# A change to a kernel

A Trainium2 kernel in raw Bass. Each change is traced through the code before it is run; then its result is given, and at the end why.

## The inputs

From the reference program:

~~~python
D_MODEL = 1024
BATCH = 1
SEQ = 512
DEPTH = 2
GRID_W = 64
CTX_LEN = 256
HEAD_DIM = 64
A_HEADS = D_MODEL // 128
A_KV_HEADS = A_HEADS // 4
A_GROUP = A_HEADS // A_KV_HEADS
B_HEADS = D_MODEL // 256
B_VDIM = 2 * HEAD_DIM
A_WIDTH = A_HEADS * HEAD_DIM
B_WIDTH = B_HEADS * B_VDIM
D_MIX = A_WIDTH + B_WIDTH
A_Q = A_HEADS * HEAD_DIM
A_KV = A_KV_HEADS * HEAD_DIM
B_QK = B_HEADS * 2 * HEAD_DIM
B_V = B_HEADS * B_VDIM
COL_SIZES = (A_Q, A_KV, A_KV, B_QK, B_QK, B_V)
D_IN = sum(COL_SIZES)
D_FF = ((8 * D_MODEL // 3 + 127) // 128) * 128
CONV_W = 3
Q_BLOCK = 128
ROPE_THETA = 10000.0
EPS = 1e-6
kernel_name = "hybrid_gqa_diffattn_convffn_dit"
_drawn_inputs = setup_inputs
def setup_inputs(seed: int = 0) -> dict:
    key = jax.random.key(seed)
    ks = jax.random.split(key, 24)
    f32 = jnp.float32
    nrm = lambda k, shape, s: jax.random.normal(k, shape, f32) * s
    return {
        "x": nrm(ks[0], (BATCH, SEQ, D_MODEL), 1.0),
        "c": nrm(ks[1], (BATCH, D_MODEL), 1.0),
        "ctx": nrm(ks[2], (BATCH, CTX_LEN, D_MODEL), 1.0),
        "c_ctx": nrm(ks[3], (D_MODEL,), 1.0),
        "w_ada": nrm(ks[4], (DEPTH, D_MODEL, 6 * D_MODEL), 0.3 * D_MODEL ** -0.5),
        "b_ada": nrm(ks[5], (DEPTH, 6 * D_MODEL), 0.02),
        "g_attn": 1.0 + nrm(ks[6], (DEPTH, D_MODEL), 0.02),
        "w_in": nrm(ks[7], (DEPTH, D_MODEL, D_IN), D_MODEL ** -0.5),
        "g_qa": 1.0 + nrm(ks[8], (DEPTH, HEAD_DIM), 0.02),
        "g_ka": 1.0 + nrm(ks[9], (DEPTH, HEAD_DIM), 0.02),
        "lam_q1": nrm(ks[10], (DEPTH, HEAD_DIM), 0.1),
        "lam_k1": nrm(ks[11], (DEPTH, HEAD_DIM), 0.1),
        "lam_q2": nrm(ks[12], (DEPTH, HEAD_DIM), 0.1),
        "lam_k2": nrm(ks[13], (DEPTH, HEAD_DIM), 0.1),
        "g_sub": 1.0 + nrm(ks[14], (DEPTH, B_VDIM), 0.02),
        "w_o": nrm(ks[15], (DEPTH, D_MIX, D_MODEL), D_MIX ** -0.5),
        "g_ffn": 1.0 + nrm(ks[16], (DEPTH, D_MODEL), 0.02),
        "w_up": nrm(ks[17], (DEPTH, D_MODEL, 2 * D_FF), D_MODEL ** -0.5),
        "conv_w": nrm(ks[18], (DEPTH, CONV_W, 2 * D_FF), CONV_W ** -0.5),
        "conv_b": nrm(ks[19], (DEPTH, 2 * D_FF), 0.02),
        "w_down": nrm(ks[20], (DEPTH, D_FF, D_MODEL), D_FF ** -0.5),
        "g_final": 1.0 + nrm(ks[21], (D_MODEL,), 0.02),
    }
def setup_inputs(seed=0):
    import zlib
    import numpy as np
    out = dict(_drawn_inputs(seed))
    spreads = {}
    factors = {'g_attn': 8.0,
     'g_qa': 8.0,
     'g_ka': 8.0,
     'lam_q1': 8.0,
     'lam_k1': 8.0,
     'lam_q2': 4.483,
     'lam_k2': 3.747,
     'g_sub': 8.0,
     'g_ffn': 8.0,
     'conv_b': 8.0,
     'g_final': 2.742}
    for name, (base, spread) in spreads.items():
        noise = np.random.default_rng([zlib.crc32(name.encode()), seed]).standard_normal(out[name].shape)
        drawn = base * np.exp(spread * noise) if base else spread * noise
        out[name] = __import__('jax').numpy.asarray(drawn.astype(out[name].dtype))
    for name, factor in factors.items():
        out[name] = (out[name] * factor).astype(out[name].dtype)
    return out
~~~

## The kernel

This version passes the check below. Parts that the changes do not touch are left out, as marked.

~~~python
import math
from contextlib import ExitStack
import concourse.bass as bass
from concourse import mybir
D = 1024
DEPTH = 2
SEQ, CTX = 512, 256
TOK = SEQ + CTX
GRID_W = 64
P = 128
HD = 64
KT = D // P
# ... lines 13 to 24 left out
RAW, RING = 2, 4
# ... lines 26 to 50 left out
def in_unit(l, p, c):
    return unit0(l) + (2 * p + c) * IN_UNITS
# ... lines 53 to 60 left out
    after = [[] for _ in range(IN_UNITS + 1)]
    if prev and prev["p"] == 0:
        xs = [(prev, x) for x in prev["tiles"]]
        after[2], after[3] = xs[:1], xs[1:3]
        if ch["p"] == 1:
            older = prev["prev"]
            after[0] = [(older, x) for x in older["tiles"][3:]]
# ... lines 68 to 70 left out
            after[u] = [(prev, x) for x in prev["tiles"][2 * u - 2:2 * u]]
# ... lines 72 to 80 left out
def chunk_plan():
    plan = []
    for l in range(DEPTH):
        last = l == DEPTH - 1
        for p in range(3):
            for c in range(2):
                ch = dict(l=l, p=p, c=c, q=len(plan), unit=in_unit(l, p, c), tiles=[])
                for t in range(TOK // P):
                    full = not (last and t >= SEQ // P)
                    if p == 0:
                        maps = [(0, 2, "k", 8), (4, 2, "q", 0)] if c == 0 else [(0, 6, "q", 2)]
                        v = (2, 2) if c == 0 else None
                    else:
                        maps = [(0, 4, "k", 4), (4, 2, "q", 0)] if c == 0 else [(0, 2, "q", 2)]
                        v = (2, 4) if c == 1 else None
                    cols = (0, CHUNK)
                    if not full:
                        maps = [m for m in maps if m[2] == "k"]
# ... lines 99 to 104 left out
                    ch["tiles"].append(dict(t=t, maps=maps, v=v, cols=cols))
# ... lines 106 to 110 left out
        for x in ch["tiles"]:
# ... lines 112 to 131 left out
def attention_plan(chunks):
    phases = []
    sid = tid = item_id = 0
    buf_user = {}
    for l in range(DEPTH):
        for p in range(3):
# ... lines 138 to 166 left out
            order = []
            tiles = chunks[6 * l + 5]["tiles"] if p == 2 else []
            first = items[0]["S"]
# ... lines 170 to 174 left out
            for i, it in enumerate(items):
# ... lines 176 to 185 left out
                rest = [("S", s) for x in items[n_front:upto] for s in x["S"]]
                n_front = max(n_front, min(upto, len(items)))
                per_t = -(-len(rest) // LEADS)
                for kind, x in back:
                    if kind == "T":
                        order += rest[:per_t]
                        rest = rest[per_t:]
                    order.append((kind, x))
                order += rest
            phases.append(dict(l=l, p=p, items=items, order=order))
    return phases
def backbone(nc, x_in, cc_in, small_in, lam_in, ada_in, w_in, out, x_spill):
# ... lines 198 to 202 left out
    phases = attention_plan(chunks)
    def chunk_of(l, p, c):
        return chunks[6 * l + 2 * p + c]
    def phase_of(l, p):
        return phases[3 * l + p]
    base = -(-nc.sbuf_base // 64) * 64
    KB = 1024
    R_X = base
    R_H = R_X + 35 * KB
    R_QKV = R_H + 48 * KB
    R_O = R_QKV + 48 * KB
    R_W = R_O + 24 * KB
    R_TAB = R_W + 40 * KB
    R_SMALL = R_TAB + 4 * KB
    at = [R_SMALL]
    def place(name, shape, dt, offset):
        return nc.alloc_sbuf_tensor_at(name, shape, dt, offset=offset)
# ... lines 220 to 226 left out
    x_sb = place("x_sb", [P, KT, TOK], f32, R_X)
    p_sb = place("p_sb", [P, PROBS, TOK], f32, R_X)
    ptmp = place("ptmp", [P, TOK], f32, R_X + 24 * KB)
    pt_at = [R_X + 27 * KB, R_X + 31 * KB, R_TAB]
    pt_hi = [place(f"pt_hi{i}", [P, SEQ], f32r, pt_at[i]) for i in range(TURNS)]
    pt_lo = [place(f"pt_lo{i}", [P, SEQ], f32r, pt_at[i] + 2 * KB) for i in range(TURNS)]
    raw = place("raw", [P, 6, CHUNK], f32, R_X)
    raw_01 = place("raw_01", [P, 6, CHUNK], f32, R_O)
    raw_10 = place("raw_10", [P, 6, CHUNK], f32, R_O + 12 * KB)
    raw_20 = place("raw_20", [P, 4, CHUNK], f32, R_O + 18 * KB)
    raw_20c = place("raw_20c", [P, 2, CHUNK], f32, R_TAB)
    rawsq = place("rawsq", [P, 6, CHUNK], f32, R_X + 9 * KB)
    split = place("split", [P, 2, 10, 2, HD], f32, R_X + 18 * KB)
    rope1 = place("rope1", [P, 6, HD], f32, R_X + 28 * KB)
    rope2 = place("rope2", [P, 6, HD], f32, R_X + 28 * KB + 1536)
    roped = place("roped", [P, 2, 6, HD], f32, R_X + 31 * KB)
    c_bc = place("c_bc", [P, 2, D], f32, R_X + 24 * KB)
    sqsum = place("sqsum", [P, TOK], f32, R_X + 32 * KB)
    h_hi = place("h_hi", [P, KT, TOK], f32r, R_H)
    h_lo = place("h_lo", [P, KT, TOK], f32r, R_H + 24 * KB)
    y_sb = place("y_sb", [P, KT, SEQ], f32, R_H)
    osq = place("osq", [P, 2, TOK], f32, R_H)
    dgo = place("dgo", [P, 4, P], f32, R_H + 6 * KB)
    qk = place("qk", [P, 12, TOK], f32r, R_QKV)
    v_hi = place("v_hi", [P, 6, 256], f32r, R_QKV + 36 * KB)
    v_lo = place("v_lo", [P, 6, 256], f32r, R_QKV + 42 * KB)
    oh = place("oh", [P, KT, TOK], f32r, R_QKV)
    ol = place("ol", [P, KT, TOK], f32r, R_QKV + 24 * KB)
    a_hi = place("a_hi", [P, 8, TOK], f32r, R_QKV)
    a_lo = place("a_lo", [P, 8, TOK], f32r, R_QKV + 24 * KB)
    o_sb = place("o_sb", [P, KT, TOK], f32, R_O)
    conv_g = place("conv_g", [P, TOK], f32, R_O)
    conv_v = place("conv_v", [P, TOK], f32, R_O + 3 * KB)
    sqt = place("sqt", [P, 2, TOK], f32, R_O)
    ht = place("ht", [P, 2, TOK], f32, R_O + 6 * KB)
    ada_first = place("ada_first", [P, FIRST_ADA, D], f32, R_H)
# ... lines 263 to 268 stand in the diff
    lamv = place("lamv", [P, DEPTH, 4, HD], f32, R_O)
    w_raw = place("w_raw", [P, RAW, UNIT], f32, R_W)
    w_hi = place("w_hi", [P, RING, UNIT], f32r, R_W + 8 * KB)
    w_lo = place("w_lo", [P, RING, UNIT], f32r, R_W + 24 * KB)
    tabs = place("tabs", [P, 4, 4, HD], f32, R_TAB)
    sm = small("sm", [P, S_END])
# ... lines 275 to 282 left out
    nlam = small("nlam", [P, DEPTH])
# ... lines 284 to 288 left out
    rs = small("rs", [P, 8])
    ri = small("ri", [P, 8])
    rl = small("rl", [P, 8])
    n_sd = small("n_sd", [P, 24])
    n_r = small("n_r", [P, 24])
    assert at[0] <= nc.sbuf_usable_end, (at[0], nc.sbuf_usable_end)
    raw_21 = place("raw_21", [P, 6, CHUNK], f32, R_H)
    split_21 = place("split_21", [P, 2, 10, 2, HD], f32, R_H + 24 * KB)
    rope1_21 = place("rope1_21", [P, 6, HD], f32, R_H + 34 * KB)
    rope2_21 = place("rope2_21", [P, 6, HD], f32, R_H + 34 * KB + 1536)
    roped_21 = place("roped_21", [P, 2, 6, HD], f32, R_H + 37 * KB)
# ... lines 300 to 307 stand in the diff
        if (ch["p"], ch["c"]) == (1, 0):
            return raw_10[:, t, :]
        if (ch["p"], ch["c"]) == (2, 0):
            return raw_20[:, t, :] if t < 4 else raw_20c[:, t - 4, :]
        if (ch["p"], ch["c"]) == (2, 1):
            return raw_21[:, t, :]
# ... lines 314 to 317 left out
    with ctx:
        ps = ctx.enter_context(nc.psum_tensor("ps", [P, 8, 512], f32))
# ... lines 320 to 324 left out
        c_ready = sem("c_ready")
        ada_loaded = [sem("ada_loaded0"), sem("ada_loaded1")]
        first_ada_loaded = [sem(f"first_ada_loaded{i}") for i in range(FIRST_ADA // ADA_GROUP)]
        ada_used = sem("ada_used")
# ... lines 329 to 339 left out
        split_lo_done = sem("split_lo_done")
# ... lines 341 to 346 left out
        exp_done = sem("exp_done")
        recip_done = sem("recip_done")
        scaled_done = sem("scaled_done")
        probs_done = sem("probs_done")
# ... lines 351 to 400 left out
        def wait_unit(e, c, i=0):
            l, r = divmod(c, LAYER_UNITS)
            done_in = l * 6 + min(r, 6 * IN_UNITS) // IN_UNITS
            if r < 6 * IN_UNITS and r % IN_UNITS == IN_UNITS - 1:
                e.wait_ge(acc_done, chunks[l * 6 + r // IN_UNITS]["tiles"][-1]["acc"] + 1)
# ... lines 406 to 413 left out
        def norm_counts(j):
            tiles = sum(n_tiles(g) for g in norms[:j])
            hs = sum(len(g) * KT for g in norms[:j])
            return tiles, hs
# ... lines 418 to 420 left out
        def stat_tiles(s):
            kind, j = s
            return 4 * n_tiles(token_groups(j)) if kind == "sub" else n_tiles(norms[j])
        def stat_index(s):
            return stat_order.index(s)
        def stat_base(s):
# ... lines 427 to 432 stand in the diff
            def load_unit(c, i=0, first=False):
                if not first:
                    sp.wait_ge(w_lo_done, 4 * i + (c - RAW + 1))
                n = unit_width(c)
                sp.dma_start(w_raw[:, c % RAW, 0:n], w_in[4 * i + c, :, 0:n]).then_inc(w_loaded[c % RAW], 16)
# ... lines 438 to 445 stand in the diff
            def units(a, b):
                for c, d in unit_runs(a, b):
                    with sp.Fori(0, (d - c) // RING) as i:
                        for j in range(RING):
                            load_unit(c + j, i)
            load_c()
            sp.dma_start(sm[:, :], small_in).then_inc(small_loaded, 16)
            sp.dma_start(lamv[:, :, :, :].rearrange("p l a k -> p (l a k)"), lam_in).then_inc(small_loaded, 16)
            for g in range(FIRST_ADA // ADA_GROUP):
                a = slice(g * ADA_GROUP, (g + 1) * ADA_GROUP)
                sp.dma_start(ada_first[:, a, :], ada_in[a, :, :].rearrange("a p k -> p a k")) \
                    .then_inc(first_ada_loaded[g], 16)
            sp.dma_start(x_sb[:, :, :], x_in).then_inc(x_loaded, 16)
            for n in range(RING):
                load_unit(n, first=n < RAW)
            a = FIRST_ADA
            for j in range(2):
                load_ada(a + j, first=True)
            for j in range(RING):
                load_unit(RING + j)
# ... lines 466 to 482 stand in the diff
            def load_mid(g):
                b = slice(g * ADA_GROUP, (g + 1) * ADA_GROUP)
                a = slice(MID_ADA + g * ADA_GROUP, MID_ADA + (g + 1) * ADA_GROUP)
                sp.dma_start(ada_first[:, b, :], ada_in[a, :, :].rearrange("a p k -> p a k")) \
                    .then_inc(first_ada_loaded[g], 16)
            for g in range((MID_END - MID_ADA) // ADA_GROUP):
                load_mid(g)
                if g:
                    load_unit(wo_unit(0) + RING + g - 1)
            for d in range(g, KT):
                load_unit(wo_unit(0) + RING + d)
            a = 5 * KT
            for part, n in enumerate(PARTS):
                u = up_unit(0, part) + RING
                with sp.Fori(0, n // 2) as i:
                    for j in (0, 2):
                        for unit in (u + j, u + j + 1):
                            load_unit(unit, i)
                        for tile in (a + j, a + j + 1):
                            load_ada(tile, i)
# ... lines 503 to 506 left out
                else:
                    for j in range(KT):
                        load_unit(u + j)
                        if part == 0 or j % 2 == 0:
                            load_ada(a)
# ... lines 512 to 515 left out
        def _(pool):
# ... lines 517 to 528 left out
            done = RING
            for l in range(DEPTH):
                for at_step, (what, p, *c) in enumerate(LAYER_STEPS):
                    if what == "project":
                        if LAYER_STEPS[at_step + 1][0] == "attend":
                            upto = in_unit(l, p, c[0]) + IN_UNITS + RING
                            units(done, upto)
# ... lines 536 to 569 stand in the diff
                for k, (bank, col) in enumerate(pieces):
                    g = stat_base(s) + cols + k
                    dg = dgo if s[0] == "sub" else dgn
                    pe.wait_ge(diag_done, g + 1)
                    nc.tensor.matmul(ps[:, bank, col:col + P], ones, dg[:, (cols + k) % 4, :],
                                     start=True, stop=True).then_inc(spread_done, 1)
            def norm_stats(j):
# ... lines 577 to 583 left out
            def three(out, lhs, rhs, first, last):
                (lh, ll), (rh, rl_) = lhs, rhs
                nc.tensor.matmul(out, lh, rh, start=first, stop=False)
                nc.tensor.matmul(out, lh, rl_, start=False, stop=False)
                return nc.tensor.matmul(out, ll, rh, start=False, stop=last)
            def turn_tile(ch, x, last_item=None):
# ... lines 590 to 592 left out
                pe.wait_ge(split_lo_done, x["his"])
# ... lines 594 to 605 left out
            def project(l, p, c):
                ch = chunk_of(l, p, c)
# ... lines 608 to 610 left out
                for u in range(IN_UNITS):
# ... lines 612 to 616 left out
                    for x in ch["tiles"]:
                        t = x["t"]
                        if u == 0:
                            if last_item is not None:
                                if t == 0:
                                    pe.wait_ge(exp_done, last_item["S"][-1]["sid"] + 1)
                                elif t == 4:
                                    pe.wait_ge(pt_lo_done, last_item["T"][-1]["tid"] + 1)
                            elif prev:
                                pe.wait_ge(acc_copied, [y["acc"] for y in prev["tiles"] if y["t"] <= t][-1] + 1)
                        c0, c1 = x["cols"]
                        for kk in range(UNIT_K):
                            k = UNIT_K * u + kk
                            tok = slice(t * P, (t + 1) * P)
                            col = slice(kk * CHUNK + c0, kk * CHUNK + c1)
# ... lines 632 to 641 left out
            def attend(l, p):
                ph = phase_of(l, p)
                a, b = chunk_of(l, p, 0), chunk_of(l, p, 1)
                stored = [x["groups"][-1][0] + 1 for x in a["tiles"] + b["tiles"] if "tile" in x]
                stored_a = [x["groups"][-1][0] + 1 for x in a["tiles"] if "tile" in x]
                v_all = [x["vn"] + 1 for ch in (a, b) for x in ch["tiles"] if x["v"]][-1]
                pe.wait_ge(qk_stored, stored_a[-1])
                left = b if p == 2 else chunk_of(l, p + 1, 0)
                pe.wait_ge(acc_copied, left["tiles"][-1]["acc"] + 1)
                complete = False
                for kind, s in ph["order"]:
# ... lines 653 to 661 left out
                    if kind == "S":
                        sid, m = s["sid"], s["m"]
# ... lines 664 to 667 left out
                        if sid >= 2:
                            pe.wait_ge(exp_done, sid - 1)
                        lhs = qk[:, qs, s["q"] * P:(s["q"] + 1) * P]
                        k0 = it["k0"]
                        while k0 < it["k1"]:
                            k1 = min(k0 + 512, it["k1"])
                            at0 = k0 - it["k0"]
                            dst = ps[:, 2 * (sid % 2) + at0 // 512, 0:k1 - k0]
# ... lines 676 to 765 left out
            for l in range(DEPTH):
# ... lines 767 to 772 left out
                first = wo_unit(l)
# ... lines 774 to 797 left out
        def _(act):
            A = nc.scalar.activation
            step = Steps(act, act_step)
# ... lines 801 to 815 left out
            def norm_hi(j):
# ... lines 817 to 820 left out
                stats_sd(("norm", j), n_tiles(groups), D, j)
# ... lines 822 to 829 left out
            def square_x(d, j, groups, i=0):
                T = groups[-1][1]
                n = KT * j + d
                if not (isinstance(i, int) and n < 2):
                    act.wait_ge(sqsum_done, 4 * i + (n - 1))
                A(sqt[:, d % 2, 0:T], x_sb[:, 4 * i + d, 0:T], ACT.Square).then_inc(sq_done, 1)
            def tile_hi(ch, x):
                if x["v"]:
                    s0, n = x["v"]
                    act.wait_ge(acc_copied, x["acc"] + 1)
                    if n == 2:
                        src = raw_of(ch, x["t"])[:, s0 * HD:(s0 + 2) * HD].rearrange("p (k d) -> p k d", k=2) \
                            .unsqueeze(2).broadcast_to([P, 2, 2, HD])
                        dst = v_hi[:, x["t"], :].rearrange("p (k a d) -> p k a d", k=2, a=2)
                    else:
                        src = raw_of(ch, x["t"])[:, s0 * HD:(s0 + n) * HD]
                        dst = v_hi[:, x["t"], :]
                    A(dst, src, ACT.Copy).then_inc(v_hi_done, 1)
# ... lines 848 to 855 left out
                for s0, n, kind, _ in x["maps"]:
# ... lines 857 to 860 left out
                    else:
                        dst = split[:, i, b:b + 2 * n:2, :, :].bitcast(f32r)
                        ins = A(dst, u.unsqueeze(2).broadcast_to([P, n, 2, HD]), ACT.Copy)
# ... lines 864 to 869 left out
                      ps[:, 6 + g % 2, 0:m * P].rearrange("p (m t) -> p m t", m=m), ACT.Copy).then_inc(qk_stored, 1)
            tiles = [x for ch in chunks for x in ch["tiles"] if "tile" in x]
            for n, x in enumerate(tiles):
                if n >= 2:
                    x["prev2"] = tiles[n - 2]["groups"][-1][0] + 1
            def chunk_copies(ch):
# ... lines 876 to 881 stand in the diff
                    A(raw_of(ch, x["t"])[:, c0:c1], ps[:, x["t"], c0:c1], ACT.Copy).then_inc(acc_copied, 1)
                if p == 0:
                    full = [x for x in ch["tiles"] if x["cols"][1] == CHUNK]
                    act.wait_ge(acc_copied, ch["tiles"][-1]["acc"] + 1)
                    n = len(full)
                    buf = raw_01 if c else raw
                    ins = A(rawsq[:, 0:n, :], buf[:, 0:n, :], ACT.Square)
                    if n < len(ch["tiles"]):
                        ins = A(rawsq[:, n:, 0:256], buf[:, n:6, 0:256], ACT.Square)
                    ins.then_inc(raw_squared, 1)
            def head_sd_step(ch):
                if ch["p"] == 0:
                    k = 2 * ch["l"] + ch["c"]
                    act.wait_ge(head_ss_done, k + 1)
                    n = 36 if len(ch["tiles"]) == 6 else 24
# ... lines 897 to 903 left out
            def store_last(xs):
                for _, x in xs[-1:]:
                    tile_store(x)
            def project(l, p, c):
                ch = chunk_of(l, p, c)
                prev = ch["prev"]
# ... lines 910 to 916 stand in the diff
                    turn_tiles(xs)
                    if u == IN_UNITS - 1:
                        store_last(xs)
                        chunk_copies(ch)
                        unit_hi(n + RING)
                    else:
# ... lines 923 to 928 left out
            def attend(l, p):
                waiting = []
                def exponentials(s):
                    it, sid, m = s["item"], s["sid"], s["m"]
                    k = it["k1"] - it["k0"]
                    act.wait_ge(bias_done, sid + 1)
                    if m == 0:
                        dst = p_sb[:, it["slots"][s["qi"]], 0:k]
# ... lines 937 to 939 left out
                    else:
                        dst = ptmp[:, 0:k]
                        if comb_no[sid] > 1:
                            act.wait_ge(probs_done, comb_no[sid] - 1)
                    src = ps[:, 2 * (sid % 2):2 * (sid % 2) + 2, :].rearrange("p a b -> p (a b)")[:, 0:k]
                    A(dst, src, ACT.Exp, bias=nb[:, sid % 8:sid % 8 + 1],
                      accum_out=rs[:, sid % 8:sid % 8 + 1]).then_inc(exp_done, 1)
                for kind, s in phase_of(l, p)["order"]:
                    if kind == "split":
                        while waiting:
                            exponentials(waiting.pop(0))
                        tile_hi(chunk_of(l, p, 1), s)
# ... lines 952 to 955 left out
                    it = s["item"]
                    if kind == "S":
# ... lines 958 to 960 left out
                    elif kind == "T":
                        if s["j"] == 0:
                            while waiting and waiting[0]["item"] is it:
# ... lines 964 to 969 left out
                        A(pt_hi[s["buf"]][:, 0:nq], ps[:, 4 + tid % TURNS, 0:nq], ACT.Copy).then_inc(pt_hi_done, 1)
                        while waiting:
                            exponentials(waiting.pop(0))
                    elif s["j"] == len(it["T"]) - 1:
# ... lines 974 to 977 left out
                        if p == 0:
                            r = slice(HD * (it["h"] % 2), HD * (it["h"] % 2) + HD)
# ... lines 980 to 984 left out
            A(c_bc[:, :, :], c_bc[:, :, :], ACT.Silu).then_inc(c_ready, 1)
# ... lines 986 to 993 left out
            for l in range(DEPTH):
# ... lines 995 to 1020 left out
                if l == 0:
                    act.wait_ge(c_loaded, 48)
                    A(c_bc[:, :, :], c_bc[:, :, :], ACT.Silu).then_inc(c_ready, 1)
# ... lines 1024 to 1028 left out
                for part, n in enumerate(PARTS):
                    pair0 = l * FF_TILES + sum(PARTS[:part])
                    A(act_scrap[:, :], sm[:, 0:1], ACT.Silu)
                    def pairs(i, part=part, pair0=pair0, groups=groups, T=T, l=l):
                        for half in range(2):
                            for gv, buf in enumerate((conv_g, conv_v)):
# ... lines 1035 to 1038 left out
                                for g, (t0, t1) in enumerate(groups):
                                    ins = A(buf[:, t0:t1], ps[:, 2 * (c % 4) + g, 0:t1 - t0], ACT.Identity,
# ... lines 1041 to 1048 left out
                    step.loop(n // 2, 0, pairs)
# ... lines 1050 to 1062 left out
                    act.wait_ge(x_spilled, 16)
            for k in range(KT):
                act.wait_ge(y_done, k + 1)
                act.dma_start(out[:, k, :], y_sb[:, k, :]).then_inc(stored, 16)
            act.wait_ge(stored, 16 * KT)
        @block.vector
        def _(dve):
# ... lines 1070 to 1075 stand in the diff
                elif isinstance(i, int) and MID_ADA <= c < MID_END:
                    dve.wait_ge(first_ada_loaded[(c - MID_ADA) // ADA_GROUP], 32)
                    w = ada_first[:, c - MID_ADA, :]
# ... lines 1079 to 1086 stand in the diff
                    ins = V.tensor_tensor_reduce(junk[:, :], w, silu_c[:, s, :], 1.0, 0.0, ALU.mult, ALU.add,
                                                 dst(s))
                    if s == streams - 1:
                        ins.then_inc(ada_used, 1)
                    else:
                        step(ins)
            def ada_straight(a, b, streams=2):
                for c in range(a, b):
                    ada_tile(c, streams, 0, lambda s: mod[:, s, c:c + 1])
            def add_bias(a, b, streams=2):
                dve.wait_ge(ada_used, b)
                for s in range(streams):
                    step(V.tensor_tensor(mod[:, s, a:b], mod[:, s, a:b], sm[:, S_BADA + a:S_BADA + b], ALU.add))
            def norm_gains(gs, scale_at, gain, streams=2):
                for s in range(streams):
                    step(V.scalar_tensor_tensor(gs[:, s, :], mod[:, s, scale_at:scale_at + KT], 1.0,
                                                sm[:, gain:gain + KT], ALU.add, ALU.mult))
            cos = sm[:, S_COS:S_COS + 4 * HD].rearrange("p (t d) -> p t d", t=4)
            sin = sm[:, S_SIN:S_SIN + 4 * HD].rearrange("p (t d) -> p t d", t=4)
            def rope_tables(l):
                for n, col in enumerate((S_GQ, S_GK)):
                    g = sm[:, col + l * HD:col + (l + 1) * HD]
                    step(V.tensor_tensor(tabs[:, 2 * n, :, :], cos, g.unsqueeze(1).broadcast_to([P, 4, HD]), ALU.mult))
                    gv = g.rearrange("p (a b d) -> p a b d", a=2, b=2)
                    for t in range(4):
                        sv = sm[:, S_SIN + t * HD:S_SIN + (t + 1) * HD].rearrange("p (a b d) -> p a b d", a=2, b=2)
                        ov = tabs[:, 2 * n + 1, t, :].rearrange("p (a b d) -> p a b d", a=2, b=2)
                        for b in range(2):
                            step(V.tensor_tensor(ov[:, :, b, :], sv[:, :, b, :], gv[:, :, 1 - b, :], ALU.mult))
            def stats_scales(s, cols, banks_of):
                no = stat_index(s) + 1
                dve.wait_ge(sd_done, no)
                step(V.reciprocal(n_r[:, 0:cols], n_sd[:, 0:cols]))
            def diag(s, k):
# ... lines 1121 to 1124 left out
                V.tensor_scalar(dg[:, k % 4, :], ident, n_r[:, k:k + 1], None, ALU.mult).then_inc(diag_done, 1)
            def add_squares(d, j, groups, i=0):
                T = groups[-1][1]
                dve.wait_ge(sq_done, 4 * i + (KT * j + d + 1))
                if not (isinstance(i, int) and d == 0):
# ... lines 1130 to 1133 left out
            def norm(j):
# ... lines 1135 to 1151 left out
                for k in range(KT):
                    for g, (t0, t1) in enumerate(groups):
                        scale = sm[:, S_GFIN + k:S_GFIN + k + 1] if final else gs[:, g, k:k + 1]
                        if final:
                            dst, done = y_sb[:, k, t0:t1], y_done
                        else:
                            dst, done = ht[:, k % 2, t0:t1], ht_done
                            if k >= 2:
                                dve.wait_ge(h_lo_done, hs + (k - 2) * len(groups) + g + 1)
                        V.scalar_tensor_tensor(dst, x_sb[:, k, t0:t1], scale, ps[:, 6 + g, 0:t1 - t0],
                                               ALU.mult, ALU.mult).then_inc(done, 1)
# ... lines 1163 to 1171 left out
                nt = len(ch["tiles"])
                rows = [(0, nt, 0, 6)] if ch["tiles"][-1]["cols"][1] == CHUNK else [(0, 4, 0, 6), (4, 6, 0, 4)]
# ... lines 1174 to 1184 left out
            def rope_tile(ch, x):
# ... lines 1186 to 1189 left out
                if x["tile"] >= 2:
                    dve.wait_ge(split_lo_done, x["prev2_his"])
                p = ch["p"]
                last = len(x["maps"]) - 1
                for n, (s0, m, kind, _) in enumerate(x["maps"]):
# ... lines 1195 to 1198 left out
                    dst = roped[:, i, s0:s0 + m, :]
                    if t >= SEQ // P:
                        if p == 0:
                            col = (S_GQ if kind == "q" else S_GK) + ch["l"] * HD
                            ins = V.tensor_tensor(dst, src, sm[:, col:col + HD].unsqueeze(1).broadcast_to([P, m, HD]),
                                                  ALU.mult)
                        else:
                            ins = V.tensor_copy(dst, src)
                    else:
# ... lines 1208 to 1213 left out
                        step.mark(V.tensor_tensor(r1, src, ct.unsqueeze(1).broadcast_to([P, m, HD]), ALU.mult))
# ... lines 1215 to 1217 left out
                        for b in range(2):
                            step.mark(V.tensor_tensor(ov[:, :, :, b, :], sv[:, :, :, 1 - b, :],
                                                      tv[:, :, b, :].unsqueeze(1).broadcast_to([P, m, 2, 16]),
                                                      ALU.mult))
                        step.wait()
                        ins = V.tensor_tensor(dst, r1, rope2[:, s0:s0 + m, :], ALU.add)
                    if n == last:
                        ins.then_inc(rope_done, 1)
                    else:
                        step.mark(ins)
            def tile_lo(ch, x):
# ... lines 1229 to 1231 left out
                for n, (s0, m, kind, _) in enumerate(x["maps"]):
                    dve.wait_ge(split_hi_done, x["his"] - len(x["maps"]) + n + 1)
                    u = roped[:, i, s0:s0 + m, :]
                    if kind == "q":
                        ins = V.scalar_tensor_tensor(split[:, i, b:b + m, 1, :], u, SCALE, split[:, i, b:b + m, 0, :],
                                                     ALU.mult, ALU.subtract)
                        b += m
                    else:
                        ins = V.tensor_tensor(split[:, i, b + 1:b + 2 * m:2, :, :],
                                              u.unsqueeze(2).broadcast_to([P, m, 2, HD]),
                                              split[:, i, b:b + 2 * m:2, :, :], ALU.subtract)
                        b += 2 * m
                    ins.then_inc(split_lo_done, 1)
# ... lines 1245 to 1258 left out
            tiles = [x for ch in chunks for x in ch["tiles"] if "tile" in x]
            for n, x in enumerate(tiles):
                if n >= 2:
                    x["prev2_his"] = tiles[n - 2]["his"]
            def turn_chunk(ch):
# ... lines 1264 to 1267 left out
                for x in ch["tiles"]:
# ... lines 1269 to 1274 left out
                    before = x if "tile" in x else None
                    if x["v"]:
                        values_lo(ch, x)
                if before:
                    tile_lo(ch, before)
            def project(l, p, c):
                ch = chunk_of(l, p, c)
# ... lines 1282 to 1296 stand in the diff
                    k = it["k1"] - it["k0"]
                    c = slice(sid % 8, sid % 8 + 1)
                    dve.wait_ge(exp_done, sid + 1)
                    ins = V.reciprocal(ri[:, c], rs[:, c])
# ... lines 1301 to 1308 stand in the diff
                def pt_rest(s):
                    tid = s["tid"]
                    nq = s["item"]["t1"] - s["item"]["t0"]
                    dve.wait_ge(pt_hi_done, tid + 1)
                    V.tensor_tensor(pt_lo[s["buf"]][:, 0:nq], ps[:, 4 + tid % TURNS, 0:nq],
                                    pt_hi[s["buf"]][:, 0:nq].bitcast(f32), ALU.subtract).then_inc(pt_lo_done, 1)
                sums, rests = [], []
                ch = chunk_of(l, p, 1)
                for kind, s in phase_of(l, p)["order"]:
# ... lines 1318 to 1328 left out
                    it = s["item"]
                    if kind == "S":
                        sid = s["sid"]
                        k = it["k1"] - it["k0"]
                        dve.wait_ge(scores_done, sid + 1)
                        src = ps[:, 2 * (sid % 2):2 * (sid % 2) + 2, :].rearrange("p a b -> p (a b)")[:, 0:k]
                        V.tensor_reduce(nb[:, sid % 8:sid % 8 + 1], src, AX.X, ALU.max, negate=True) \
# ... lines 1336 to 1341 left out
                    elif kind == "T":
                        while sums and (sums[0][0]["item"] is it or sums[0][1]):
# ... lines 1344 to 1352 left out
            step.mark(V.memset(eps[:, :], EPS))
            V.memset(zero[:, :], 0.0).then_inc(a_lo_done, 1)
            dve.wait_ge(small_loaded, 32)
            for l in range(DEPTH):
                for n in range(2):
                    step(V.tensor_tensor_reduce(ht[:, 0, 0:HD],
                                                lamv[:, l, 2 * n, :], lamv[:, l, 2 * n + 1, :], 1.0, 0.0,
                                                ALU.mult, ALU.add, lamw[:, 2 * l + n:2 * l + n + 1]))
            V.tensor_scalar(gsub[:, 0:1], sm[:, S_GSUB:S_GSUB + 1], 1.0 - LAM_INIT[0], None, ALU.mult) \
                .then_inc(lam_sum, 1)
            step(V.tensor_scalar(gsub[:, 1:2], sm[:, S_GSUB + 1:S_GSUB + 2], 1.0 - LAM_INIT[1], None, ALU.mult))
            dve.wait_ge(c_ready, 1)
            ada_straight(0, FIRST_ADA)
# ... lines 1366 to 1369 left out
            for l in range(DEPTH):
                step(V.tensor_tensor(nlam[:, l:l + 1], lamw[:, 2 * l + 1:2 * l + 2], lamw[:, 2 * l:2 * l + 1],
                                     ALU.subtract))
                step(V.tensor_scalar(nlam[:, l:l + 1], nlam[:, l:l + 1], -LAM_INIT[l], None, ALU.add))
# ... lines 1374 to 1376 left out
            for l in range(DEPTH):
# ... lines 1378 to 1411 left out
                for d in range(KT):
                    update(wo_unit(l) + d, 2 * KT, d)
                    add_squares(d, 2 * l + 1, groups)
                    if l == 0:
                        if d == 0:
                            dve.wait_ge(c_ready, 3)
# ... lines 1418 to 1422 left out
                for part, n in enumerate(PARTS):
                    pair0 = l * FF_TILES + sum(PARTS[:part])
                    ada0 = 5 * KT + 2 * sum(PARTS[:part]) + (KT if part else 0)
                    def pairs(i, part=part, pair0=pair0, l=l, groups=groups, T=T, ada0=ada0):
                        for half in range(2):
                            for gv, buf in enumerate((conv_g, conv_v)):
# ... lines 1429 to 1431 left out
                                for tap in range(2):
                                    w = wcol + 2 * tap
                                    for g, (t0, t1) in enumerate(groups):
                                        dst = buf[:, t0 + 1:t1] if tap == 0 else buf[:, t0:t1 - 1]
# ... lines 1436 to 1442 left out
                                    if tap == 0:
                                        step.wait()
# ... lines 1445 to 1457 left out
                        if l == 0:
                            dve.wait_ge(ada_used, 4 * i + (ada0 + 4))
# ... lines 1460 to 1484 left out
def kernel(x, c, ctx, c_ctx, w_ada, b_ada, g_attn, w_in, g_qa, g_ka, lam_q1, lam_k1, lam_q2, lam_k2,
# ... lines 1486 to 1494 left out
    def tiles(w):
# ... lines 1496 to 1557 left out
~~~

## The check

Each version is built for the chip and then run in the instruction-level simulator with its race detector on. The run must end, and the outputs must be finite and agree with the reference within bounds. A version can fail by a data race, a semaphore race, a deadlock, NaN or inf, wrong values, a read of memory that it has not written, or a refusal by the build. The simulator fills memory that was never written with NaN and refuses most reads of bytes that still belong to an earlier tile.

## Change 1, to the kernel above

~~~diff
--- before.py
+++ after.py
@@ -263,6 +263,8 @@
     ada_b = [place(f"ada_b{i}", [P, D], f32, R_O + (14 + 4 * i) * KB) for i in range(2)]
     ada_junk = place("ada_junk", [P, D], bf16, R_O + 12 * KB)
     c_inner = place("c_inner", [P, 2, D], f32, R_X + 9 * KB)
+    ada_early = [place("ada_early0", [P, D], f32, R_X + 4608), place("ada_early1", [P, D], f32, R_TAB)]
+    junk_early = place("junk_early", [P, D], bf16, R_O + 21 * KB)
     ada_inner = [place("ada_inner0", [P, D], f32, R_O + 12 * KB), place("ada_inner1", [P, D], f32, R_TAB)]
     junk_inner = place("junk_inner", [P, D], bf16, R_O + 16 * KB)
     dgn = place("dgn", [P, 4, P], f32, R_O + 22 * KB)
@@ -300,8 +302,12 @@
     def turn_buffers(ch):
         return (split_21, rope1_21, rope2_21, roped_21) if (ch["p"], ch["c"]) == (2, 1) \
             else (split, rope1, rope2, roped)
-    def is_inner(c, i=0):
-        return isinstance(i, int) and 3 * KT <= c < 4 * KT
+    def ada_place(c, i=0):
+        if isinstance(i, int) and 3 * KT <= c < 3 * KT + 4:
+            return ada_early[c % 2], c_inner, junk_early
+        if isinstance(i, int) and 3 * KT + 4 <= c < 4 * KT:
+            return ada_inner[c % 2], c_inner, junk_inner
+        return ada_b[c % 2], c_bc, ada_junk
     def raw_of(ch, t):
         if (ch["p"], ch["c"]) == (0, 1):
             return raw_01[:, t, :]
@@ -427,6 +433,13 @@
             return sum(stat_tiles(r) for r in stat_order[:stat_index(s)])
         sub_oh = [sum(KT * len(token_groups(k)) for k in range(l)) for l in range(DEPTH)]
         sub_sq = [sum(4 for k in range(l)) for l in range(DEPTH)]
+        scaled_no, comb_no = {}, {}
+        for ph in phases:
+            for kind, s in ph["order"]:
+                if kind == "S" and s["m"] == s["item"]["maps"] - 1:
+                    scaled_no[s["sid"]] = len(scaled_no) + 1
+                if kind == "S" and s["m"] == 1:
+                    comb_no[s["sid"]] = len(comb_no) + 1
         block = ctx.enter_context(nc.Block())
         @block.sync
         def _(sp):
@@ -438,8 +451,7 @@
             def load_ada(c, i=0, first=False):
                 if not first:
                     sp.wait_ge(ada_used, 4 * i + (c - 1))
-                dst = ada_inner if is_inner(c, i) else ada_b
-                sp.dma_start(dst[c % 2][:, :], ada_in[4 * i + c, :, :]).then_inc(ada_loaded[c % 2], 16)
+                sp.dma_start(ada_place(c, i)[0][:, :], ada_in[4 * i + c, :, :]).then_inc(ada_loaded[c % 2], 16)
             def load_c(dst=c_bc):
                 sp.dma_start(dst[:, :, :].rearrange("p a k -> p (a k)"),
                              cc_in.partition_broadcast(P)).then_inc(c_loaded, 16)
@@ -466,17 +478,26 @@
                 if j:
                     load_ada(a + 2 * j)
                     load_ada(a + 2 * j + 1)
-            u = in_unit(0, 2, 0)
+            u = in_unit(0, 1, 1)
             units(2 * RING, u + RING)
             sp.wait_ge(pv_done, phase_of(0, 0)["items"][-1]["T"][-1]["tid"] + 1)
             load_c(c_inner)
-            sp.wait_ge(split_lo_done, chunk_of(0, 1, 0)["tiles"][-1]["his"])
-            for a in range(3 * KT, 3 * KT + 4):
-                load_ada(a, first=a < 3 * KT + 2)
+            a = 3 * KT
+            for j in range(2):
+                load_ada(a + j, first=True)
             for j in range(RING):
                 load_unit(u + RING + j)
-            for a in range(3 * KT + 4, 4 * KT):
-                load_ada(a)
+            load_ada(a + 2)
+            load_ada(a + 3)
+            sp.wait_ge(split_lo_done, chunk_of(0, 1, 0)["tiles"][-1]["his"])
+            load_ada(a + 4)
+            load_ada(a + 5)
+            u = in_unit(0, 2, 0)
+            load_unit(u + RING)
+            load_ada(a + 6)
+            load_ada(a + 7)
+            for j in range(1, RING):
+                load_unit(u + RING + j)
             units(u + 2 * RING, wo_unit(0) + RING)
             sp.wait_ge(o_lo_done, sub_oh[1])
             load_c()
@@ -536,34 +557,24 @@
                             done = upto
                         continue
                     for kind, s in phase_of(l, p)["order"]:
-                        if kind != "S" or s["m"]:
+                        if kind != "S" or s["m"] != s["item"]["maps"] - 1:
                             continue
                         it, sid = s["item"], s["sid"]
                         k = it["k1"] - it["k0"]
                         pool.wait_ge(recip_done, sid + 1)
+                        if s["m"]:
+                            pool.wait_ge(probs_done, comb_no[sid])
                         buf = p_sb[:, it["slots"][s["qi"]], 0:k]
-                        nc.gpsimd.tensor_tensor(buf, buf, ri[:, sid % 8:sid % 8 + 1].broadcast_to([P, k]),
+                        r = (sid - s["m"]) % 8
+                        nc.gpsimd.tensor_tensor(buf, buf, ri[:, r:r + 1].broadcast_to([P, k]),
                                                 ALU.mult).then_inc(scaled_done, 1)
                 upto = min(up_unit(l, 0) + RING, N_UNITS)
                 units(done, upto)
                 end = min(unit0(l + 1) + RING, N_UNITS)
                 units(upto, end)
                 done = end
-        scaled_no = {}
-        for ph in phases:
-            for kind, s in ph["order"]:
-                if kind == "S" and s["m"] == 0:
-                    scaled_no[s["sid"]] = len(scaled_no) + 1
-        comb_no = {}
-        for ph in phases:
-            for kind, s in ph["order"]:
-                if kind == "S" and s["m"] == 1:
-                    comb_no[s["sid"]] = len(comb_no) + 1
         def wait_probs(e, it):
-            if it["maps"] == 1:
-                e.wait_ge(scaled_done, scaled_no[it["S"][-1]["sid"]])
-            else:
-                e.wait_ge(probs_done, comb_no[it["S"][-1]["sid"]])
+            e.wait_ge(scaled_done, scaled_no[it["S"][-1]["sid"]])
         @block.tensor
         def _(pe):
             def spread_stats(s, cols, pieces):
@@ -876,6 +887,8 @@
                 q, l, p, c = ch["q"], ch["l"], ch["p"], ch["c"]
                 for x in ch["tiles"]:
                     act.wait_ge(acc_done, x["acc"] + 1)
+                    if l == 0 and (p, c) == (1, 1) and x["t"] == 3:
+                        act.wait_ge(ada_used, 3 * KT + 4)
                     if l == 0 and (p, c) == (2, 0) and x["t"] == 4:
                         act.wait_ge(ada_used, 4 * KT)
                     c0, c1 = x["cols"]
@@ -910,7 +923,7 @@
                 after = turn_schedule(chunks, ch)
                 for u in range(IN_UNITS):
                     n = ch["unit"] + u
-                    if l == 0 and (p, c) == (2, 0) and u == 0:
+                    if l == 0 and (p, c) == (1, 1) and u == 0:
                         act.wait_ge(c_loaded, 32)
                         A(c_inner[:, :, :], c_inner[:, :, :], ACT.Silu).then_inc(c_ready, 1)
                     xs = after[u]
@@ -1070,6 +1083,7 @@
             V = nc.vector
             step = Steps(dve, dve_step)
             def ada_tile(c, streams, i, dst):
+                buf, silu_c, junk = ada_place(c, i)
                 if isinstance(i, int) and c < FIRST_ADA:
                     dve.wait_ge(first_ada_loaded[c // ADA_GROUP], 16)
                     w = ada_first[:, c, :]
@@ -1079,8 +1093,7 @@
                 else:
                     loads = c - FIRST_ADA if c < MID_ADA else c - FIRST_ADA - (MID_END - MID_ADA)
                     dve.wait_ge(ada_loaded[c % 2], 32 * i + 16 * (loads // 2 + 1))
-                    w = (ada_inner if is_inner(c, i) else ada_b)[c % 2][:, :]
-                silu_c, junk = (c_inner, junk_inner) if is_inner(c, i) else (c_bc, ada_junk)
+                    w = buf[:, :]
                 if not isinstance(i, int) or c > 0:
                     dve.wait_ge(ada_used, 4 * i + c)
                 for s in range(streams):
@@ -1282,15 +1295,15 @@
                 if ch["after"] is not None:
                     dve.wait_ge(pv_done, phase_of(l, ch["after"])["items"][-1]["T"][-1]["tid"] + 1)
                 if l == 0 and (p, c) == (2, 0):
-                    dve.wait_ge(c_ready, 2)
-                    ada_straight(3 * KT, 3 * KT + 4)
+                    ada_straight(3 * KT + 4, 4 * KT)
                 if ch["prev"]:
                     turn_chunk(ch["prev"])
                 elif l == 0:
                     ada_straight(2 * KT, 3 * KT)
                     add_bias(2 * KT, 3 * KT)
-                if l == 0 and (p, c) == (2, 0):
-                    ada_straight(3 * KT + 4, 4 * KT)
+                if l == 0 and (p, c) == (1, 1):
+                    dve.wait_ge(c_ready, 2)
+                    ada_straight(3 * KT, 3 * KT + 4)
             def attend(l, p):
                 def finish(s):
                     it, sid = s["item"], s["sid"]
@@ -1301,8 +1314,8 @@
                     ins.then_inc(recip_done, 1)
                     if s["m"] == 1:
                         dve.wait_ge(recip_done, sid + 1)
-                        step(V.tensor_scalar(rl[:, c], ri[:, c], nlam[:, l:l + 1], None, ALU.mult))
-                        dve.wait_ge(scaled_done, scaled_no[sid - 1])
+                        first = slice((sid - 1) % 8, (sid - 1) % 8 + 1)
+                        step(V.tensor_scalar(rl[:, c], ri[:, c], nlam[:, l:l + 1], rs[:, first], ALU.mult, ALU.mult))
                         buf = p_sb[:, it["slots"][s["qi"]], 0:k]
                         V.scalar_tensor_tensor(buf, ptmp[:, 0:k], rl[:, c], buf, ALU.mult, ALU.add) \
                             .then_inc(probs_done, 1)
~~~

### Trace

1. Hunks in order.
- Placement: `ada_early0` at R_X+4608 (4 KB), `ada_early1` at R_TAB (4 KB), `junk_early` at R_O+21 KB (2 KB bf16).
- `is_inner` becomes `ada_place`: tiles 24–27 use early buffers, 28–31 inner buffers, the rest `ada_b`.
- `scaled_no` and `comb_no` move ahead of the blocks; `scaled_no` now counts each item's last map.
- SP: `load_ada` uses `ada_place`; `c_inner` and tiles 24–31 are loaded earlier, `c_inner` and tiles 24 and 25 before unit 16, the rest between units 19 and 21.
- Pool: the scale runs after the combine, using `ri` of map 0. `wait_probs` waits only on `scaled_done`.
- ACT: new wait `ada_used` ≥ 28 at chunk (1,1) t=3; the Silu of `c_inner` moves to (1,1).
- DVE: `ada_tile` uses the new places; tiles 24–27 run after the turn in (1,1), 28–31 before the turn in (2,0); `rl` takes `rs` of map 0, and the wait on `scaled_done` is gone.

2. Sizes. `raw` takes R_X to R_X+9 KB (`rawsq` follows), so CHUNK is 384 and a raw tile is 1536 bytes. UNIT is 1024 (8 KB for two `w_raw` slots), so UNIT_K is 2 and IN_UNITS is 4. Then `in_unit(0,1,1)` is 12 and `in_unit(0,2,0)` is 16. Nothing new is allocated beyond the old regions.

3. `ada_early0` covers 4608–8704, which is raw tiles 3, 4 and part of 5. Who else uses it? `p_sb` of attention 0 does, but SP first waits `pv_done` for its last T. Chunk (1,0) uses `raw_10`. Chunk (1,1) writes `raw` t=3 only after `act.wait_ge(ada_used, 3 * KT + 4)`; t=4 and 5 follow in the same ACT stream. Closed.

4. `ada_early1` at R_TAB overlaps `tabs` and `pt_hi[2]`/`pt_lo[2]`. The latter end with `pv_done`. Could roping of (1,0) still need `tabs`? The choice of table is in left-out lines. The old code ran tiles 25 and 27 through R_TAB before turning (1,1), also p=1, and context tiles take the gain columns only for p=0. The printed lines therefore fit p=1 roping straight from `sm`. `raw_20c` waits `ada_used` ≥ 32.

5. `junk_early` is R_O+21 to 23 KB. `raw_10` is 9 KB from 12 KB, ending at exactly 21. `dgn` begins at 22, but its PE reads belong to a norm already consumed. `raw_20` covers 18–24 KB; ACT writes it in (2,0), after its wait for 28 used tiles in (1,1). `o_sb` tiles of attention 0 are the first 12 KB. Closed.

6. `c_inner` is R_X+9 to 17 KB. It overlaps `rawsq`, used only for p=0, and `p_sb`. It is loaded after `pv_done`; the turn buffers begin at 18 KB. Its last read is tile 31, and ACT waits for 32 used tiles during (2,0) before it goes on. `c_loaded` 32 and `c_ready` 2 keep their places before 48 and 3. Closed.

7. Can SP's new order deadlock? `units(8, 16)` ends with unit 15, which needs `w_lo_done` 14, so unit 13 split; with `unit_hi(n + RING)` that happens at n=9, in chunk (1,0). At n=11 unit 15 is wanted and is loaded. Pool's span before attention is `in_unit + 4 + 4`, 16 for (1,0). So attention 0 needs no unit past 15, and `pv_done` can be reached.

8. After it, tiles 24 and 25 load. Units 16 and 17 need units 14 and 15 split; 18 needs 16 (n=12); 19 needs 17 (n=13). Tile 26 waits `ada_used` 25, which needs DVE through turning (1,0). ACT's last `turn_tiles` and `store_last` for that chunk stand before `chunk_copies`, so its wait for 28 does not hold back the turn. Tile 27 waits 26. DVE then reaches 28 and ACT's t=3 copy proceeds.

9. Tile 28 goes into R_O+12 KB, over `raw_10`, after `split_lo_done` of (1,0)'s last tile and `ada_used` 27. Tile 29 goes into R_TAB after `ada_used` 28, so tile 27's reads are over. Unit 20 waits for unit 18, split at n=14. Tiles 30 and 31 wait 29 and 30, reached by DVE's `ada_straight(28, 32)` before the (1,1) turn. Unit 21 waits for 19, split at n=15; 22 waits for 20 at n=16. Then `units(24, …)` continues. No cycle, no skipped or repeated unit. `ada_loaded` still counts tiles in order, alternately per parity.

10. Arithmetic. With e0, e1 the exponentials and r=1/sum, `rl` = r1·nlam·sum0; the combine gives e1·r1·nlam·sum0 + e0; Pool multiplies by r0. The result is e0·r0 + nlam·e1·r1, as before. Both pointer scalars, `nlam` and `rs`, are fp32 [P,1], so they share a dtype, as the Trainium skill's Vector page requires of a pair. Finite sums up to 768 cause no trouble.

11. Counts. For two maps, `scaled_no` is entered at m=1 and `S[-1]` has m=1, so `wait_probs` finds its key. Pool's `probs_done` number is set once per pair. For one map, m=0 is the last map and nothing changes. Both dictionaries exist before Pool is traced. Pool reads and writes `buf` after `probs_done`; PE transposes after `scaled_done`. No two writers overlap.

12. Can `rs[:, first]` be overwritten early? For pair (sid, sid+1) the slot returns at sid+8. ACT's map-1 exponential sid+3 waits `probs_done` of sid+1, which follows the `rl` instruction through `step`. Exponential sid+8 stands later in ACT's stream. Closed.

13. Can `ri` be overwritten before Pool reads it? The old DVE wait on `scaled_done` is gone, and Pool now reads slot sid%8 after the combine. DVE writes it again at `finish` of sid+8. Four query blocks with two maps make eight S, so that slot belongs to the next item. `finish` itself waits only `exp_done` and `recip_done`, so the order must come through exponential sid+8 or an earlier wait in DVE's stream.

14. Some S of the next item are put ahead of the first T. ACT, however, drains only its own item before T (`waiting[0]["item"] is it`), copies `pt_hi`, then runs `while waiting: exponentials(...)`. Where exponential sid+8 is among these, it follows T of the old item, hence PE's `wait_probs`, hence all of that item's Pool scales. With two early S (the two score buffers of `sid % 2`) this holds: S8 and S9 need only exponentials 6 and 7. LEADS, ACT's three S lines and DVE's flush lines are left out, so a longer lead cannot be excluded.

15. Weighing. The loads, buffers, counts and arithmetic close. The riskiest access is Pool's later read of `ri`; it closes through `wait_probs` before T and the deferred `while waiting` exponentials, with some hidden lines behind that. The forecast is a pass; a data race on `ri` is the remaining danger.

Verdict before the run: it passes the check (chance of passing: 73 in 100).

### Result

The version failed with a data race.

~~~text
RaceCondition: Single-core race (core 0)
WRITE(ri_120) without proper synchronization with prior op READ(ri_120) which is Pool instruction #78, but this WRITE is only synchronized with Pool instructions through #75.
Prior Instruction I-853 :  PL TensorTensor wait:S[probs_done]>=1 out=[dt.float32@p_sb_50_set:[[6144, 128], [1, 768]]] in=[dt.float32@p_sb_50_set:[[6144, 128], [1, 768]], dt.float32@ri_120_set:[[8, 128], [0, 768]]] op=AluOpType.mult  update:S[scaled_done]++1
Current Instruction I-14033 : DVE Reciprocal wait:S[exp_done]>=57 out=[dt.float32@ri_120_set:[[8, 128], [1, 1]]] in=[dt.float32@rs_119_set:[[8, 128], [1, 1]]]  update:S[recip_done]++1
~~~

## Trying a fix

DVE's `V.reciprocal` behind `exp_done` 57 is `finish` of sid 56, writing `ri` slot 0. Pool #78, behind `probs_done` 1, scales the first pair; likely sid 48 and 49, it reads that slot through `r = (sid - s["m"]) % 8`. The write is ordered only after Pool #75. Change 1 moved this read behind the combine and deleted `dve.wait_ge(scaled_done, scaled_no[sid - 1])`, which had ordered it. Step 14's route through `wait_probs` does not hold for exponential 56. Likely a left-out early flush issues it before the old item's T. A repair can order each reuse after the scale eight sids back, keyed at sid-8 or, for its map 0, sid-7. Waiting just before the reciprocal keeps the new combine order; the old wait would deadlock there.

~~~diff
--- before.py
+++ after.py
@@ -1311,4 +1311,7 @@
                     c = slice(sid % 8, sid % 8 + 1)
                     dve.wait_ge(exp_done, sid + 1)
+                    if sid >= 8:
+                        old = sid - 8 if sid - 8 in scaled_no else sid - 7
+                        dve.wait_ge(scaled_done, scaled_no[old])
                     ins = V.reciprocal(ri[:, c], rs[:, c])
                     ins.then_inc(recip_done, 1)
~~~

For sid 56 the wait counts the scale keyed 49, so Pool #78 has read slot 0 before the reciprocal. That scale needs only reciprocals and combines earlier in DVE's stream, so no cycle appears, across phases too. `scaled_done` rises on Pool alone, in order. The new risks are a key or count that disagrees with the left-out sid numbering, and a later fault that the first hid; both look small. Chance of passing: 88 in 100.

The patched version passed the check.

The pass confirms that the missing edge was the fault; the patched version was not run on a chip. The patch cures it and keeps the change's order of combine and scale, giving up only DVE's lead over Pool beyond eight sids. The early flush is a guess at left-out lines.

"the old wait would deadlock there" is false of the old line as written: `scaled_no[sid - 1]` now lacks its key, so tracing the kernel would stop with a key error. Only a wait for the pair's own scale, which now follows its combine, would deadlock. "needs only" omits Pool's own earlier `units`.

## Why change 1 failed

`ri` has eight columns, so `finish` may write one again only after Pool's read of its previous value. The rule comes from the code and the message. Before the change DVE followed Pool's scaling of the first map in every pair through its own wait, ahead of the combine.

A chip could be harmed: the Trainium skill's overview calls unsynchronised access by independent engines a real hazard, and a lagging Pool would scale by a later score's reciprocal (not run).

The trace in hindsight. Step 14 went wrong. Step 13 had the right pair, the missing wait and distance eight, but step 14 closed it with "With two early S (the two score buffers of `sid % 2`) this holds". Two score buffers limit only scores still awaiting their exponentials: `pe.wait_ge(exp_done, sid - 1)` frees a buffer as soon as one is done. They do not limit how far exponentials run ahead of Pool. Step 15 repeats the error where it says that the read of `ri` "closes through `wait_probs` before T", and the forecast of a pass rests on it.

The printed code pointed the other way. `p_sb` has 24 KB before `ptmp`, room for eight slots of 3 KB, so with step 13's four blocks an item two items can be in flight: sixteen sids on eight `ri` columns. `attention_plan` places `rest[:per_t]`, next-item scores, before each T. Step 13's four blocks per item were also assumed; the item construction is not printed.

To carry over. When a change delays a reader of a rotating column or drops a wait the writer had on that reader, find a wait that orders the reader before the column's next write; a buffer count elsewhere in the pipeline bounds the lead only where the wait that frees a buffer follows that reader.
